# Moving the layer-1 gate-projection weight loads from the sync queue to the scalar queue, and regrouping the semaphores of the gate loads and the output-norm gain

A Trainium2 kernel in raw Bass, reviewed for correctness before it was run.

## The reference

~~~python
import jax, jax.numpy as jnp
from jax import lax
import numpy as np
D_MODEL = 1024
BATCH = 1
SEQ = 256
DEPTH = 2
GRID_W = 64
N_MEM = 256
HEAD_DIM = 64
NORM_EPS = 1e-6
MEM_HEADS = 4
MEM_DIM = MEM_HEADS * HEAD_DIM
MIX_DIM = D_MODEL - MEM_DIM
NA_HEADS = MIX_DIM // HEAD_DIM
NA_WIN_H = 8
NA_WIN_W = 16
NA_QBLK_W = 16
NA_KBLK_W = NA_QBLK_W + NA_WIN_W
NA_IN = 3 * MIX_DIM + MEM_DIM
GLA_HEADS = 4
GLA_DK = MIX_DIM // 2 // GLA_HEADS
GLA_DV = MIX_DIM // GLA_HEADS
GLA_GATE_RANK = 16
GLA_TAU = 16.0
GLA_CHUNK = 64
GLA_IN = 2 * GLA_HEADS * GLA_DK + 2 * MIX_DIM + 2 * GLA_GATE_RANK + MEM_DIM
N_GROUPS = 4
EXPERTS_PER_GROUP = 8
N_EXPERTS = N_GROUPS * EXPERTS_PER_GROUP
TOP_K = 2
EXPERT_FF = 512
MOE_BLOCK = 256
N_NA_LAYERS = (DEPTH + 1) // 2
N_GLA_LAYERS = DEPTH // 2
kernel_name = "hybrid_na_gla_hmoe_encoder"
def rms_norm(x, g):
    xf = x.astype(jnp.float32)
    y = xf * lax.rsqrt(jnp.mean(xf * xf, axis=-1, keepdims=True) + NORM_EPS)
    return (y * g.astype(jnp.float32)).astype(x.dtype)
def neighbourhood_attention(q, k, v, rpb):
    B, T, H, Dh = q.shape
    rows = T // GRID_W
    kh = min(NA_WIN_H, rows)
    ncb = GRID_W // NA_QBLK_W
    n_keys = kh * NA_KBLK_W
    scale = HEAD_DIM ** -0.5
    qcol = np.arange(GRID_W).reshape(ncb, NA_QBLK_W)
    kcol = (np.clip(np.arange(ncb) * NA_QBLK_W - NA_WIN_W // 2, 0, GRID_W - NA_KBLK_W)[:, None]
            + np.arange(NA_KBLK_W))
    cstart = np.clip(qcol - NA_WIN_W // 2, 0, GRID_W - NA_WIN_W)
    col_in = ((kcol[:, None, :] >= cstart[:, :, None])
              & (kcol[:, None, :] < cstart[:, :, None] + NA_WIN_W))
    dcol = np.clip(kcol[:, None, :] - qcol[:, :, None], 1 - NA_WIN_W, NA_WIN_W - 1) + NA_WIN_W - 1
    rstart = np.clip(np.arange(rows) - kh // 2, 0, rows - kh)
    drow = rstart[:, None] + np.arange(kh)[None, :] - np.arange(rows)[:, None] + NA_WIN_H - 1
    bias = rpb.astype(jnp.float32)[:, drow[:, :, None, None, None], dcol[None, None]]
    bias = jnp.where(col_in[None, None, None], bias, -jnp.inf)
    bias = bias.transpose(1, 0, 3, 4, 2, 5).reshape(rows, H, ncb, NA_QBLK_W, n_keys)
    kg = k.reshape(B, rows, GRID_W, H, Dh)
    vg = v.reshape(B, rows, GRID_W, H, Dh)
    qg = q.reshape(B, rows, GRID_W, H, Dh).transpose(1, 0, 2, 3, 4)
    def row_block(args):
        r0, q_row, b_row = args
        def gather(a):
            a = lax.dynamic_slice_in_dim(a, r0, kh, axis=1)[:, :, kcol]
            return a.transpose(0, 2, 1, 3, 4, 5).reshape(B, ncb, n_keys, H, Dh)
        k_blk, v_blk = gather(kg), gather(vg)
        q_blk = q_row.reshape(B, ncb, NA_QBLK_W, H, Dh)
        s = jnp.einsum('bjqhd,bjnhd->bhjqn', q_blk, k_blk,
                       preferred_element_type=jnp.float32) * scale + b_row
        p = jax.nn.softmax(s, axis=-1).astype(v.dtype)
        o = jnp.einsum('bhjqn,bjnhd->bjqhd', p, v_blk)
        return o.reshape(B, GRID_W, H, Dh)
    out = lax.map(row_block, (jnp.asarray(rstart, jnp.int32), qg, bias))
    return out.transpose(1, 0, 2, 3, 4).reshape(B, T, H * Dh)
def gla_chunked(q, k, v, log_a):
    B, T, H, dk = q.shape
    dv = v.shape[-1]
    c = GLA_CHUNK
    n = T // c
    chunk = lambda a: a.reshape(B, n, c, H, a.shape[-1]).transpose(0, 1, 3, 2, 4)
    q, k, v, log_a = chunk(q), chunk(k), chunk(v), chunk(log_a)
    b = jnp.cumsum(log_a, axis=3)
    b_mid = b[:, :, :, c // 2 - 1:c // 2]
    b_last = b[:, :, :, -1:]
    a = jnp.einsum('bnhid,bnhjd->bnhij', q * jnp.exp(b - b_mid), k * jnp.exp(b_mid - b))
    a = jnp.where(jnp.tril(jnp.ones((c, c), dtype=bool)), a, 0.0)
    o_intra = jnp.einsum('bnhij,bnhjv->bnhiv', a, v)
    q_st = jnp.moveaxis(q * jnp.exp(b), 1, 0)
    k_st = jnp.moveaxis(k * jnp.exp(b_last - b), 1, 0)
    v_st = jnp.moveaxis(v, 1, 0)
    dec = jnp.moveaxis(jnp.exp(b_last[:, :, :, 0]), 1, 0)
    def step(S, xs):
        qs, ks, vs, d = xs
        o = jnp.einsum('bhid,bhdv->bhiv', qs, S)
        S = S * d[..., None] + jnp.einsum('bhjd,bhjv->bhdv', ks, vs)
        return S, o
    S0 = jnp.zeros((B, H, dk, dv), jnp.float32)
    _, o_inter = lax.scan(step, S0, (q_st, k_st, v_st, dec))
    o = o_intra + jnp.moveaxis(o_inter, 0, 1)
    return o.transpose(0, 1, 3, 2, 4).reshape(B, T, H, dv)
def gla_mixer(u, gate_up, gate_bias, out_norm):
    B, T, _ = u.shape
    kd = GLA_HEADS * GLA_DK
    q, k, v, g, r_f, r_b, mq = jnp.split(
        u, np.cumsum([kd, kd, MIX_DIM, MIX_DIM, GLA_GATE_RANK, GLA_GATE_RANK]), axis=-1)
    heads = lambda a, d: a.astype(jnp.float32).reshape(B, T, GLA_HEADS, d)
    q = heads(q, GLA_DK) * (GLA_DK ** -0.5)
    k = heads(k, GLA_DK)
    v = heads(v, GLA_DV)
    def log_decay(r, d):
        z = (r @ gate_up[d]).astype(jnp.float32) + gate_bias[d].astype(jnp.float32)
        return heads(jax.nn.log_sigmoid(z) / GLA_TAU, GLA_DK)
    flip = lambda a: a[:, ::-1]
    o_fwd = gla_chunked(q, k, v, log_decay(r_f, 0))
    o_bwd = flip(gla_chunked(flip(q), flip(k), flip(v), flip(log_decay(r_b, 1))))
    o = rms_norm(o_fwd + o_bwd, out_norm).astype(u.dtype).reshape(B, T, MIX_DIM)
    return o * jax.nn.silu(g), mq
def memory_attention(mq, mkv):
    B, T, _ = mq.shape
    q = mq.reshape(B, T, MEM_HEADS, HEAD_DIM)
    k, v = jnp.split(mkv, 2, axis=-1)
    k = k.reshape(B, -1, MEM_HEADS, HEAD_DIM)
    v = v.reshape(B, -1, MEM_HEADS, HEAD_DIM)
    s = jnp.einsum('bthd,bmhd->bhtm', q, k, preferred_element_type=jnp.float32) * (HEAD_DIM ** -0.5)
    p = jax.nn.softmax(s, axis=-1).astype(v.dtype)
    return jnp.einsum('bhtm,bmhd->bthd', p, v).reshape(B, T, MEM_DIM)
def hierarchical_moe(x, w_group, b_group, w_router, b_router, w1, w3, w2):
    B, T, D = x.shape
    xt = x.reshape(-1, D)
    n_tok = xt.shape[0]
    g_prob = jax.nn.softmax((xt @ w_group).astype(jnp.float32) + b_group.astype(jnp.float32), axis=-1)
    g_gate, g_idx = lax.top_k(g_prob, 1)
    e_logits = ((xt @ w_router).astype(jnp.float32) + b_router.astype(jnp.float32)
                ).reshape(n_tok, N_GROUPS, EXPERTS_PER_GROUP)
    e_logits = jnp.take_along_axis(e_logits, g_idx[:, :, None], axis=1)[:, 0]
    top_l, top_i = lax.top_k(e_logits, TOP_K)
    gate = jax.nn.softmax(top_l, axis=-1) * g_gate
    expert = g_idx * EXPERTS_PER_GROUP + top_i
    n_asg = n_tok * TOP_K
    a_exp = expert.reshape(-1)
    a_tok = jnp.repeat(jnp.arange(n_tok, dtype=jnp.int32), TOP_K)
    a_w = gate.reshape(-1)
    order = jnp.argsort(a_exp)
    s_exp = a_exp[order]
    counts = jnp.zeros((N_EXPERTS,), jnp.int32).at[a_exp].add(1)
    padded = (counts + MOE_BLOCK - 1) // MOE_BLOCK * MOE_BLOCK
    start = jnp.cumsum(counts) - counts
    pend = jnp.cumsum(padded)
    pstart = pend - padded
    dest = pstart[s_exp] + jnp.arange(n_asg, dtype=jnp.int32) - start[s_exp]
    n_blocks = -(-n_asg // MOE_BLOCK) + N_EXPERTS
    n_rows = n_blocks * MOE_BLOCK
    row_tok = jnp.full((n_rows,), n_tok, jnp.int32).at[dest].set(a_tok[order])
    row_w = jnp.zeros((n_rows,), x.dtype).at[dest].set(a_w[order].astype(x.dtype))
    block_start = jnp.arange(n_blocks, dtype=jnp.int32) * MOE_BLOCK
    block_exp = jnp.minimum(jnp.sum(block_start[:, None] >= pend[None, :], axis=1), N_EXPERTS - 1)
    x_pad = jnp.concatenate([xt, jnp.zeros((1, D), xt.dtype)], axis=0)
    xb = x_pad[row_tok].reshape(n_blocks, MOE_BLOCK, D)
    def expert_block(args):
        xi, e = args
        return (jax.nn.silu(xi @ w1[e]) * (xi @ w3[e])) @ w2[e]
    yb = lax.map(expert_block, (xb, block_exp)).reshape(n_rows, D)
    y = jnp.zeros((n_tok + 1, D), x.dtype).at[row_tok].add(yb * row_w[:, None])[:n_tok]
    return y.reshape(B, T, D)
def setup_inputs(seed: int = 0) -> dict:
    key = jax.random.key(seed)
    ks = jax.random.split(key, 21)
    nrm = lambda k, shape, s: jax.random.normal(k, shape, jnp.float32) * s
    D = D_MODEL
    return {
        "x": nrm(ks[0], (BATCH, SEQ, D), 1.0),
        "mem": nrm(ks[1], (BATCH, N_MEM, D), 1.0),
        "mem_norm": 1.0 + nrm(ks[2], (D,), 0.02),
        "final_norm": 1.0 + nrm(ks[3], (D,), 0.02),
        "norm_mix": 1.0 + nrm(ks[4], (DEPTH, D), 0.02),
        "norm_ffn": 1.0 + nrm(ks[5], (DEPTH, D), 0.02),
        "w_mem_kv": nrm(ks[6], (DEPTH, D, 2 * MEM_DIM), D ** -0.5),
        "w_out": nrm(ks[7], (DEPTH, D, D), D ** -0.5),
        "na_w_in": nrm(ks[8], (N_NA_LAYERS, D, NA_IN), D ** -0.5),
        "na_rpb": nrm(ks[9], (N_NA_LAYERS, NA_HEADS, 2 * NA_WIN_H - 1, 2 * NA_WIN_W - 1), 0.1),
        "gla_w_in": nrm(ks[10], (N_GLA_LAYERS, D, GLA_IN), D ** -0.5),
        "gla_gate_up": nrm(ks[11], (N_GLA_LAYERS, 2, GLA_GATE_RANK, GLA_HEADS * GLA_DK), GLA_GATE_RANK ** -0.5),
        "gla_gate_bias": nrm(ks[12], (N_GLA_LAYERS, 2, GLA_HEADS * GLA_DK), 0.1),
        "gla_out_norm": 1.0 + nrm(ks[13], (N_GLA_LAYERS, GLA_DV), 0.02),
        "moe_w_group": nrm(ks[14], (DEPTH, D, N_GROUPS), D ** -0.5),
        "moe_b_group": nrm(ks[15], (DEPTH, N_GROUPS), 0.01),
        "moe_w_router": nrm(ks[16], (DEPTH, D, N_EXPERTS), D ** -0.5),
        "moe_b_router": nrm(ks[17], (DEPTH, N_EXPERTS), 0.01),
        "moe_w1": nrm(ks[18], (DEPTH, N_EXPERTS, D, EXPERT_FF), D ** -0.5),
        "moe_w3": nrm(ks[19], (DEPTH, N_EXPERTS, D, EXPERT_FF), D ** -0.5),
        "moe_w2": nrm(ks[20], (DEPTH, N_EXPERTS, EXPERT_FF, D), EXPERT_FF ** -0.5),
    }
def reference(x, mem, mem_norm, final_norm, norm_mix, norm_ffn, w_mem_kv, w_out,
              na_w_in, na_rpb, gla_w_in, gla_gate_up, gla_gate_bias, gla_out_norm,
              moe_w_group, moe_b_group, moe_w_router, moe_b_router, moe_w1, moe_w3, moe_w2):
    B, T, _ = x.shape
    mem_n = rms_norm(mem, mem_norm)
    for i in range(DEPTH):
        h = rms_norm(x, norm_mix[i])
        mkv = mem_n @ w_mem_kv[i]
        j = i // 2
        if i % 2 == 0:
            u = h @ na_w_in[j]
            q, k, v, mq = jnp.split(u, [MIX_DIM, 2 * MIX_DIM, 3 * MIX_DIM], axis=-1)
            hd = lambda a: a.reshape(B, T, NA_HEADS, HEAD_DIM)
            mix = neighbourhood_attention(hd(q), hd(k), hd(v), na_rpb[j])
        else:
            mix, mq = gla_mixer(h @ gla_w_in[j], gla_gate_up[j], gla_gate_bias[j], gla_out_norm[j])
        att = memory_attention(mq, mkv)
        x = x + jnp.concatenate([mix, att], axis=-1) @ w_out[i]
        x = x + hierarchical_moe(rms_norm(x, norm_ffn[i]), moe_w_group[i], moe_b_group[i],
                                 moe_w_router[i], moe_b_router[i], moe_w1[i], moe_w3[i], moe_w2[i])
    return rms_norm(x, final_norm)
_drawn_inputs = setup_inputs
def setup_inputs(seed=0):
    import zlib
    import numpy as np
    out = dict(_drawn_inputs(seed))
    spreads = {}
    factors = {'mem_norm': 8.0,
     'final_norm': 27.043,
     'moe_b_group': 29.672,
     'na_rpb': 4.206,
     'gla_gate_up': 4.6,
     'gla_gate_bias': 8.0,
     'gla_out_norm': 31.44,
     'moe_b_router': 8.0,
     'norm_ffn': 2.672}
    for name, (base, spread) in spreads.items():
        noise = np.random.default_rng([zlib.crc32(name.encode()), seed]).standard_normal(out[name].shape)
        drawn = base * np.exp(spread * noise) if base else spread * noise
        out[name] = __import__('jax').numpy.asarray(drawn.astype(out[name].dtype))
    for name, factor in factors.items():
        out[name] = (out[name] * factor).astype(out[name].dtype)
    return out
~~~

## The kernel before

This version passed the check below.

Parts that the change does not touch are left out, as marked.

~~~python
from contextlib import ExitStack
import concourse.bass as bass
from concourse import mybir
F32 = mybir.dt.float32
I32 = mybir.dt.int32
U32 = mybir.dt.uint32
ALU = mybir.AluOpType
ACT = mybir.ActivationFunctionType
AX_X = mybir.AxisListType.X
P = 128
D = 1024
T = 256
TT = T // P
KC = D // P
EPS = 1e-6
GRID = 64
DH = 64
MIX = 768
NPAIR = 6
MPAIR = 2
RPB_H, RPB_W = 15, 31
NA_DR = 6
HG, DK, DV, CH = 4, 96, 192, 64
NCH = T // CH
NG, EG = 4, 8
NE = NG * EG
FF = 512
E4 = 4
CAP = 32
NQ = NE // E4
SELS = 2 * NQ + 2
FILLS = 12
SLOT = 4096
SLOTS = 11
EXTRA, EXTRA_AT, KEPT = 11, 3, 2240
XSLOTS = 8
PAIRS = NQ // 2
KV_AT, FNORM_AT = 3, 4
ORDER = ((1, 2, 3, 4, 5, 7, 8, 0, 6, 9), (3, 9, 0, 1, 2, 7, 10, 8, 6, 4, 5))
SLICED = [(0,)] + [()] * (NQ - 2) + [(2,)]
LAPS = 2 * FILLS // XSLOTS
PIECES = ((0, 512, 6, (4, 6)), (512, 256, 7, (5, 7)), (768, 256, 3, (0, 1)))
BIG = 1e30
CHOSEN = 1024.0
C_ID, C_ONE, C_TRI, C_IOTA, C_IOTAM, C_THR, C_NAM, C_MF, C_MB = 0, 128, 256, 384, 416, 448, 456, 520, 584
C_END = 648
NBANK = {0: (0, 2), 1: (4, 6), 2: (4, 6), 4: (6, 4)}
SEAM = ((4, 6), (2, 3))
KB, VB, WOB, OB, KSTB = (0, 3), (1, 3), ((0, 2), (4, 2)), (2, 0), (0, 1, 7, 6)
LGB, POSB, CNTB = (4, 6), (5, 7), 2
XS_NTH = {1: 0}
MASKS = 6
HALF, WIDE = MIX // 2, MIX // 2 + 32
HALF_D = D // 2
GAIN = {0: 0, 1: 1, 2: 5, 3: 3, 4: 6}
N1 = NPAIR + MPAIR
SMALL = 16 * 15
GATE_UPS = 16 * 8
GATES = GATE_UPS + 16
def make_consts():
    import numpy as np
    c = np.zeros((P, C_END), np.float32)
    c[:, C_ID:C_ID + P] = np.eye(P)
    c[:, C_ONE:C_ONE + P] = 1.0
    c[:, C_TRI:C_TRI + P] = np.triu(np.ones((P, P)), 1) - CHOSEN * np.eye(P)
    c[:, C_IOTA:C_IOTA + 32] = np.arange(32)
    c[:, C_IOTAM:C_IOTAM + 32] = np.arange(32) - CHOSEN
    c[:, C_THR:C_THR + 8] = CAP * (np.arange(8) + 1)
    col = GRID - 1 - np.arange(P) % GRID
    start = np.clip(col - 8, 0, GRID - 16)
    key = np.arange(GRID)
    inside = (key[None] >= start[:, None]) & (key[None] < start[:, None] + 16)
    c[:, C_NAM:C_NAM + GRID] = np.where(inside, 0.0, -BIG)
    j = np.arange(P) % CH
    i = np.arange(CH)
    c[:, C_MF:C_MF + CH] = i[None] >= j[:, None]
    c[:, C_MB:C_MB + CH] = i[None] <= j[:, None]
    return c
def build(nc, x, mem, mem_norm, final_norm, norm_mix, norm_ffn, w_mem_kv, w_out, na_w_in, na_rpb, gla_w_in,
          gla_gate_up, gla_gate_bias, gla_out_norm, moe_w_group, moe_b_group, moe_w_router, moe_b_router,
          moe_w1, moe_w3, moe_w2, consts, out):
    with ExitStack() as ctx:
        def sb(name, shape, dt=F32):
            return ctx.enter_context(nc.sbuf_tensor(name, shape, dt))
        def sem(name):
            return ctx.enter_context(nc.semaphore(name))
# ... lines 87 to 116 left out
        ps = ctx.enter_context(nc.psum_tensor("ps", [P, 8, 512], F32))
# ... lines 118 to 148 left out
        asum = cut(ring, 10 * SLOT + 2048, HG, TT, CH)
        state = [[cut(work, (3 * d + i) * HG * DV, HG, DV, parts=DK) for i in range(3 - d)] for d in range(2)]
        state[1].append(cut(ring, 10 * SLOT + 2560, HG, DV, parts=DK))
        gnorm = cut(ring, 10 * SLOT + 3328, DV)
        gup = wlog[:, 0].rearrange("p k n -> p (k n)")[:, 0:2 * DK]
        ks = cut(tail, 0, 2, HG * T, parts=DK)
# ... lines 155 to 334 left out
        def expert_fills(l, n_fills, pre):
# ... lines 336 to 341 left out
            return slots, there
        fills0, there0 = expert_fills(0, NQ * FILLS + 1, PRE0)
        landed_v1 = [[(ring_in[EXTRA], count[EXTRA] + 32), (ring_in[6], count[6] + 32)], (ring_in[1], count[1] + 16)]
        landed_mq1 = (ring_in[0], count[0] + 16)
# ... lines 346 to 348 left out
        for slot, n in ((EXTRA, 2), (6, 3), (3, 8), (9, 4), (0, 1), (1, 1), (2, 2), (4, 1)):
            count[slot] += 16 * n
        fills1, there1 = expert_fills(1, NQ * FILLS, PRE1)
        free0 = {7: (at_o, N1), 8: (at_o, N1), 1: (ring_used, 3), 2: (ring_used, 3), 3: (ring_used, 4), 4: (ring_used, 5),
                 5: (ring_used, 6), 0: (ring_used, PRE0 - 1), 6: (ring_used, PRE0), 9: (rt_mm, 2)}
# ... lines 354 to 367 left out
        class Extra:
# ... lines 369 to 373 left out
            def used(self, pair, n):
                return pair * (2 * FILLS) + (XSLOTS + n)
            def more_pieces(self, c):
                return 0
# ... lines 378 to 380 left out
        def first_fill(l, g):
            return g * FILLS + (l == 0 and g >= KV_AT)
        w1v = [moe_w1[l].rearrange("e (p k) f -> p e (k f)", k=KC) for l in range(2)]
        w3v = [moe_w3[l].rearrange("e (p k) f -> p e (k f)", k=KC) for l in range(2)]
# ... lines 385 to 388 left out
        def small_loads():
            loads = [(gcol[:, 3, :], norm_mix[1].rearrange("(k p) -> p k", p=P))]
            for l in range(2):
                loads += [(gcol[:, 2 + 2 * l, :], norm_ffn[l].rearrange("(p k) -> p k", k=KC)),
                          (gcol[:, 5 + l, :], norm_ffn[l].rearrange("(k p) -> p k", p=P)),
                          (wlog[:, l, :, 0:NG], moe_w_group[l].rearrange("(k p) n -> p k n", p=P)),
                          (wlog[:, l, :, NG:NG + NE], moe_w_router[l].rearrange("(k p) n -> p k n", p=P)),
                          (rbias[:, l, 0:NG], moe_b_group[l:l + 1, :].to_broadcast([P, NG])),
                          (rbias[:, l, NG:NG + NE], moe_b_router[l:l + 1, :].to_broadcast([P, NE]))]
            assert SMALL == 16 * (len(loads) + 2)
            return loads
        def gate_loads():
            return [
                (gup[32 * h + 16 * d:32 * h + 16 * d + 16, d * DK:(d + 1) * DK], gla_gate_up[0, d][:, h * DK:(h + 1) * DK])
# ... lines 403 to 405 left out
        def _(sp):
# ... lines 407 to 415 left out
            def load(rn, slot, l, g, f, sliced):
                w, i = f // 4, f % 4
                whole = (w1v, w3v, w2v)[w][l]
                if w in sliced:
                    dst = slot_view(slot).rearrange("p (e n) -> p e n", e=E4)
                    src = whole[:, bass.ds(g * E4, E4), i * 1024:i * 1024 + 1024]
                else:
                    dst = slot_view(slot).unsqueeze(1)
                    src = whole[:, bass.ds(g * E4 + i, 1), :]
                sp.dma_start(dst, src).then_inc(rn.ring_in[slot], 16)
            def further(l, n0):
                sp.wait_ge(rt_n, l + 1)
                lo, hi = rounds(sp, l)
                with sp.If(hi > lo):
                    sp.wait_ge(ring_used, main[l].used(0, n0))
                    with sp.Fori(lo, hi) as r:
                        with sp.Fori(0, PAIRS) as pair:
                            for s in range(2):
                                for f in range(FILLS):
                                    n = s * FILLS + f
                                    slot, _ = extra.fill(0, n)
                                    sp.wait_ge(more_used, extra.used(r * PAIRS + pair, n - XSLOTS + 1))
                                    load(extra, slot, l, pair * 2 + s, f, ())
                    sp.wait_ge(again[l], 3)
                    sp.sem_inc(sp_spare, 1)
            def experts(l):
                for g in range(NQ):
                    n0 = first_fill(l, g)
                    if g == NQ - 1:
                        further(l, n0)
                    if l == 0 and g == KV_AT:
                        free(0, n0 - 1)
                        sp.dma_start(kvw[1], rows(w_mem_kv[1], 256, 512)).then_inc(ring_in[kv_slot], 16)
                    order = [f for f in range(FILLS)]
                    if (l, g) == (1, 0):
                        order = [f for f in order if f != EXTRA_AT]
                        order.insert(EXTRA_AT + 3, EXTRA_AT)
                    for f in order:
                        if l == 0 and g == 0 and main[0].slots[f] == 7:
                            sp.wait_ge(at_tr, N1)
                            sp.wait_ge(s_memT, 1)
                            sp.dma_start(kw1, rows(w_mem_kv[1], 0, 256)).then_inc(ring_in[EXTRA], 16)
                        if l == 0 and g == 0 and f == FILLS - 1:
                            sp.wait_ge(s_gup0, 1)
                            for dst, src in gate_loads():
                                sp.dma_start(dst, src).then_inc(s_gate, 16)
                        free(l, n0 + f)
                        if g == NQ - 1 and f >= FILLS - 2:
                            slot, half = main[l].slots[n0 + f], f - (FILLS - 2)
                            dst = half_columns(slot)
                            src = w2v[l][:, g * E4:g * E4 + E4, 2 * D:4 * D].rearrange("p e (j n) -> p j e n", j=2)
                            for i in ((0,), (1, 2))[half]:
                                c0, n, _, _ = PIECES[i]
                                for j in range(2):
                                    there = ring_in[slot] if j == 1 and i != 1 else piece_in[i]
                                    sp.dma_start(dst[:, j, :, c0 - 512 * half:c0 - 512 * half + n],
                                                 src[:, j, :, c0:c0 + n]).then_inc(there, 16)
                            continue
                        load(main[l], main[l].slots[n0 + f], l, g, f, SLICED[g])
            sp.sem_inc(more_used, XSLOTS)
            for half in range(2):
                k = slice(4 * half, 4 * half + 4)
                sp.dma_start(kvw[0][:, k, 0:256], rows(w_mem_kv[0], 0, 256)[:, k, :]).then_inc(ring_in[(8, 0)[half]], 16)
            sp.dma_start(kvw[0][:, :, 256:512], rows(w_mem_kv[0], 256, 512)).then_inc(s_memv, 16)
            sp.dma_start(xres[:], x[0].rearrange("(a p) d -> p a d", p=P)).then_inc(s_x, 16)
            sp.dma_start(cst[:, 256:C_END], consts[:, 256:C_END]).then_inc(s_cst2, 16)
            sp.dma_start(mqw0, rows(win0, 3 * MIX, 3 * MIX + 256)).then_inc(ring_in[2], 16)
            sp.dma_start(vw0, rows(win0, 2 * MIX, 3 * MIX)).then_inc(ring_in[1], 16)
            for q in range(NPAIR // 2):
                for t in range(2):
                    c0 = t * MIX + q * 2 * P
                    sp.dma_start(qkw2[q][t], rows(win0, c0, c0 + 2 * P)).then_inc(ring_in[3 + q], 16)
                if q == 0:
                    for r in range(2):
                        for i in range(NA_DR):
                            src = bass.AP(tensor=na_rpb.tensor,
                                          offset=na_rpb.offset + (i + 5 - r) * RPB_W + 15 - (GRID - 1),
                                          ap=[[1, GRID], [RPB_H * RPB_W, 2 * NPAIR], [1, GRID]])
                            sp.dma_start(rpbt[64 * r:64 * r + 64, :, i, :], src).then_inc(s_rpb, 16)
            sp.dma_start(wow[0][1], wo_src[0][1]).then_inc(ring_in[6], 16)
            with nc.allow_non_contiguous_dma(reason="gains and 768 gate biases, feature on the partition"):
                for dst, src in small_loads():
                    sp.dma_start(dst, src).then_inc(s_small, 16)
                for d in range(2):
                    sp.dma_start(gbias[:, d, :], gla_gate_bias[0, d].rearrange("(h p) -> p h", p=DK)).then_inc(s_small, 16)
            sp.wait_ge(ring_used, 1)
            sp.dma_start(wow[0][0], wo_src[0][0]).then_inc(ring_in[0], 16)
            experts(0)
            def last_use(slot):
                n = max(i for i in range(len(fills0)) if fills0[i] == slot)
                return PRE0 + n + 1
            sp.wait_ge(ring_used, last_use(6))
            for half in range(2):
                k, there = slice(4 * half, 4 * half + 4), ring_in[(EXTRA, 6)[half]]
                sp.dma_start(vw1[0][:, k, 0:HALF], chunk_rows(win1, MIX, MIX + HALF)[:, k, :]).then_inc(there, 16)
                sp.dma_start(vw1[0][:, k, HALF:WIDE], chunk_rows(win1, 3 * MIX, 3 * MIX + 32)[:, k, :]).then_inc(there, 16)
            sp.wait_ge(ring_used, last_use(0))
            sp.dma_start(mqw1, chunk_rows(win1, 3 * MIX + 32, 3 * MIX + 288)).then_inc(ring_in[0], 16)
            sp.wait_ge(ring_used, max(last_use(3), last_use(9)))
            for t in range(2):
                for j in range(3):
                    slot = 3 if 3 * t + j < 4 else 9
                    for c0, w0, n in ((0, j * DK, DK), (DK, 3 * DK + 32 * j, 32)):
                        sp.dma_start(qkw1[t][j][:, :, c0:c0 + n],
                                     chunk_rows(win1, t * HG * DK + w0, t * HG * DK + w0 + n)).then_inc(ring_in[slot], 16)
            sp.wait_ge(ring_used, max(last_use(0), last_use(1), last_use(2)))
            sp.dma_start(vw1[1], chunk_rows(win1, MIX + HALF, 2 * MIX)).then_inc(ring_in[1], 16)
            for half in range(2):
                c0 = 2 * MIX + half * HALF
                sp.dma_start(gw1[half], chunk_rows(win1, c0, c0 + HALF)).then_inc(ring_in[2], 16)
            sp.wait_ge(ring_used, last_use(4))
            sp.dma_start(wow[1][1], wo_src[1][1]).then_inc(ring_in[4], 16)
            sp.wait_ge(v_mm, 1 + TT)
            sp.dma_start(wow[1][0], wo_src[1][0]).then_inc(ring_in[6], 16)
            sp.dma_start(gnorm, gla_out_norm[0:1, :].to_broadcast([P, DV])).then_inc(s_gate, 16)
            experts(1)
            sp.wait_ge(fin_first, 1)
            sp.wait_ge(fin_ready, 2)
            sp.dma_start(out[0, 0:P, :], fin[:, 0, :]).then_inc(s_out, 16)
            sp.wait_ge(s_out, 32)
        @block.gpsimd
        def _(pool):
            pool.wait_ge(s_cst2, 16)
            pool.wait_ge(s_rbc0, 2)
            pool.wait_ge(ring_used, 1)
            nc.gpsimd.tensor_tensor(memT, memT, rbc0.unsqueeze(1).to_broadcast([P, KC, T]), ALU.mult).then_inc(s_memT, 1)
            pool.wait_ge(s_rpb, 16 * 2 * NA_DR)
            rows_of = rpbt.rearrange("p h i c -> p (h i) c")
            for part in range(MASKS):
                n = 2 * NPAIR * NA_DR // MASKS
                nc.gpsimd.tensor_tensor(rows_of[:, part * n:(part + 1) * n, :], rows_of[:, part * n:(part + 1) * n, :],
                                        cst[:, C_NAM:C_NAM + GRID].unsqueeze(1).to_broadcast([P, n, GRID]),
                                        ALU.add).then_inc(s_mask, 1)
            pool.wait_ge(first.sel_ready, 1)
            nc.gpsimd.memset(gup, 0.0).then_inc(s_gup0, 1)
            pool.wait_ge(first.added, NQ * 4 + 2)
            kc = ks.rearrange("p d (n c) -> p d n c", c=CH)
            nc.gpsimd.memset(ks, 1.0).then_inc(resets, 1)
            pool.wait_ge(resets, 1)
            nc.gpsimd.memset(kc[:, 0, :, 0:1], 0.0).then_inc(resets, 1)
            nc.gpsimd.memset(kc[:, 1, :, CH - 1:CH], 0.0).then_inc(resets, 1)
        @block.tensor
        def _(pe):
            def arrived(a):
                pe.wait_ge(*a)
            def keep_warm(n, bank):
                for _ in range(n):
                    pe.matmul(ps[:, bank, :], ident, cst[:, 0:512], start=True, stop=True)
            def transpose_half(i, src, a, bank, half):
                for k in range(4 * half, 4 * half + 4):
                    feature = src[:, a, k::KC] if i < 2 else src[:, a, k * P:(k + 1) * P]
                    t = pe.transpose(ps[:, bank, (k % 4) * P:(k % 4) * P + P], feature, ident)
                return t
            def transpose_tile(i, src, a, bank):
                transpose_half(i, src, a, bank, 0)
                transpose_half(i, src, a, bank + 1, 1).then_inc(n_tr, 1)
            def transposes(i, src):
                for a in range(TT):
                    pe.wait_ge(n_xs, TT * XS_NTH[i] + a + 1)
                    transpose_tile(i, src, a, NBANK[i][a])
            def mem_k(l):
                w = kvw[0] if l == 0 else kw1
# ... lines 578 to 582 left out
                for k0 in (0, 4):
                    if l == 0 and k0 == 4:
                        arrived(landed_kv0[1])
                        pe.wait_ge(n_hTa, TT)
# ... lines 587 to 591 left out
            def mem_v(l):
# ... lines 593 to 599 left out
                else:
                    slot, there = main[0].fill(0, KV_AT * FILLS)
                    pe.wait_ge(ring_in[slot], there)
                for a in range(TT):
                    if l == 0 and a == 1:
                        transposes(1, xs)
                    for k in range(KC):
# ... lines 607 to 659 left out
            def logits(l, a, ks):
                for k in ks:
                    if a == 1 and k == 0:
                        pe.wait_ge(n_half, l + 1)
                    elif k == 0 or (a == 1 and k == 4):
                        pe.wait_ge(n_hT, TT * (2 * l + 2) + a + 1)
                    t = pe.matmul(ps[:, LGB[l], a * 64:a * 64 + NG + NE], hTs[l][:, k, a * P:(a + 1) * P], wlog[:, l, k, :],
# ... lines 667 to 886 left out
            for p in range(NPAIR):
# ... lines 888 to 904 left out
                if p >= 1:
                    pe.wait_ge(at_oT, n - 1)
                    weighted(n - 1, pT0, v_na(p - 1))
            pe.wait_ge(s_cst2, 16)
            arrived(landed_wo0[0])
            arrived(landed_wo0[1])
# ... lines 911 to 962 left out
            pe.wait_ge(r_cp, 1)
            pe.wait_ge(s_gate, GATE_UPS)
            for d in range(2):
                for h in range(HG):
# ... lines 967 to 1100 left out
        def _(act_e):
# ... lines 1102 to 1143 left out
            def copy_kv(l):
                if l == 0:
# ... lines 1146 to 1150 left out
                    return
                act_e.wait_ge(ring_used, main[0].used(0, KV_AT * FILLS + 1))
                nc.scalar.copy(vm[l].rearrange("p a n -> p (a n)"), ps[:, VB[l], :]).then_inc(kv_cp, 1)
                act_e.wait_ge(kv_cp, 3 + 1)
# ... lines 1155 to 1159 left out
            def exps(l, n, prob, raw):
                act_e.wait_ge(at_mx, n + 1)
                for h in range(2):
                    for a in range(TT):
                        i = 2 * h + a
                        src = ps[:, 2 + h, a * T:(a + 1) * T] if raw else prob[:, h, a, :]
                        nc.scalar.activation(prob[:, h, a, :], src, ACT.Exp, bias=st[:, 40 + i:41 + i],
                                             scale=tok_q[:, a:a + 1] if l else DH ** -0.5 if raw else 1.0,
                                             accum_out=st[:, 44 + i:45 + i]).then_inc(at_ex, 1)
# ... lines 1169 to 1196 left out
            def quad(rn, c, pick_count, pair, n0, halves, last_of=None):
                if pick_count is None and c == 0:
                    keep_k1()
                for half in range(2 if pick_count is not None else 0):
# ... lines 1201 to 1227 left out
            def further(l):
                act_e.wait_ge(rt_n, l + 1)
                lo, hi = rounds(act_e, l)
                with act_e.If(hi > lo):
                    with act_e.Fori(lo, hi) as r:
                        with act_e.Fori(0, PAIRS) as pair:
                            for s in range(2):
                                quad(extra, r * NQ + pair * 2 + s, r * NQ + pair * 2 + s, r * PAIRS + pair, s * FILLS,
                                     r * NQ + pair * 2 + (s + 1))
                    act_e.wait_ge(again[l], 3)
            def experts(l):
                for g in range(NQ):
                    if l == 0 and g == KV_AT:
                        copy_kv(1)
                    if l == 1 and g == 1:
                        act_e.dma_start(fnorm[0:1, :], final_norm.rearrange("(o d) -> o d", o=1)).then_inc(s_fn, 16)
                    if l == 1 and g == FNORM_AT:
                        act_e.wait_ge(s_fn, 16 + 1)
                        for half in range(2):
# ... lines 1247 to 1273 left out
            nc.scalar.copy(mqT0.rearrange("p m t -> p (m t)"), ps[:, 2, :]).then_inc(mq_cp, 1)
            for m in range(MPAIR):
                exps(0, m, prob0, True)
                if m == 0:
                    act_e.wait_ge(v_mm, 1)
                else:
                    act_e.wait_ge(ring_used, 3)
                nc.scalar.copy(v0[:, m, :].rearrange("p (b n) -> p b n", b=2), ps[:, 0:2, 0:384]).then_inc(v_cp, 1)
                copy_pT(0, m, pT0)
                if m == 0:
                    copy_o(0, 0, 6)
            for p in range(NPAIR):
                n = MPAIR + p
                if p % 2 == 0:
                    act_e.wait_ge(qk_mm, p // 2 + 1)
                else:
                    act_e.wait_ge(ring_used, 3 + (p + 1) // 2)
                nc.scalar.copy(by_row(qk[:, p % 2, 0, :]), by_row(ps[:, p % 2, 0:T])[:, :, ::-1]).then_inc(qk_cp, 1)
                nc.scalar.copy(qk[:, p % 2, 1, :], ps[:, p % 2, T:2 * T]).then_inc(qk_cp, 1)
                if p >= 1:
                    copy_pT(0, n - 1, pT0)
                copy_o(0, n - 1, p - 1 if p >= 1 else 7)
                exps(0, n, prob0, False)
            copy_pT(0, N1 - 1, pT0)
            copy_o(0, N1 - 1, NPAIR - 1)
            table(ACT.Sqrt)
            norm(2)
            route(0)
            experts(0)
            for a in range(TT):
                act_e.wait_ge(n_trh, 2 + a)
                four_columns(3, a, 0, SEAM[0][a], hT1)
            second_halves(0)
            act_e.wait_ge(s_tok1, 1)
            def copy_v1(half, a):
                nc.scalar.mul(v1[:, a, half * HALF:half * HALF + HALF], ps[:, a, 0:HALF], tok_v[:, a:a + 1]).then_inc(v_cp, 1)
            for a in range(TT):
                act_e.wait_ge(v_mm, 1 + a + 1)
                nc.scalar.mul(rk1[:, a, :], ps[:, a, HALF:WIDE], tok_r[:, a:a + 1]).then_inc(rk_cp, 1)
                copy_v1(0, a)
            act_e.wait_ge(rk_tr, 1)
            nc.scalar.copy(rT, ps[:, 7, 0:T]).then_inc(r_cp, 1)
            act_e.wait_ge(ring_used, B1 + 1)
            nc.scalar.copy(mqT1.rearrange("p m t -> p (m t)"), ps[:, 5, :]).then_inc(mq_cp, 1)
            act_e.wait_ge(l_na, 1)
            nc.scalar.activation(ki, ki, ACT.Exp).then_inc(l_ex, 1)
            act_e.wait_ge(l_ex, 1)
            nc.scalar.activation(ki, ki, ACT.Ln, bias=1.0).then_inc(l_ln, 1)
            def copy_qk(j):
                if j < 2:
                    act_e.wait_ge(gq_mm, j + 1)
                else:
                    act_e.wait_ge(ring_used, B1 + 3)
                for dst, src in ((slice(0, DK), slice(0, DK)), (slice(32 * j, 32 * j + 32), slice(DK, P))):
                    h = j if dst.start == 0 and dst.stop == DK else HG - 1
                    nc.scalar.mul(qT[dst, h, :], ps[src, 4 + j, 0:T], DK ** -0.5).then_inc(gq_cp, 1)
                    nc.scalar.copy(kT[dst, h, :], ps[src, 4 + j, T:2 * T]).then_inc(gq_cp, 1)
            copy_qk(0)
            copy_qk(1)
# ... lines 1333 to 1368 left out
            for a in range(TT):
# ... lines 1370 to 1373 left out
                for h in range(HG):
                    i = HG * a + h
                    nc.scalar.activation(sqj[:, i * DV:(i + 1) * DV], ps[:, OB[a] + h // 2, (h % 2) * DV:(h % 2 + 1) * DV],
                                         ACT.Square, accum_out=st[:, 64 + i:65 + i]).then_inc(o_sq, 1)
                act_e.wait_ge(o_var, a + 1)
# ... lines 1379 to 1396 left out
        def _(dve):
            V = nc.vector
# ... lines 1399 to 1412 left out
            def columns(i, a, hdst):
                dve.wait_ge(n_tr, TT * i + a + 1)
                b, nb = NBANK[i][a], 1 if i == 0 else 2
                V.tensor_tensor(hdst[:, 0:4 * nb, a * P:(a + 1) * P],
                                ps[:, b:b + nb, :].rearrange("p b (k t) -> p (b k) t", t=P),
                                gcol[:, GAIN[i], 0:4 * nb].unsqueeze(2).to_broadcast([P, 4 * nb, P]), ALU.mult).then_inc(n_hT, 1)
            def scale_tokens(i, dst):
                for a in range(TT):
                    V.tensor_scalar(dst[:, a, :], norm_src(i)[:, a, :], tile_scale(i, a), None, ALU.mult).then_inc(n_xs, 1)
            def softmax_max(l, n, prob, raw):
                dve.wait_ge(at_sc, n + 1)
                if raw:
# ... lines 1425 to 1428 left out
                    else:
                        V.tensor_tensor(st[:, 40:44].rearrange("p (h a) -> p h a", h=2),
                                        st[:, 36:40].rearrange("p (h a) -> p h a", h=2),
                                        tok_max.unsqueeze(1).to_broadcast([P, 2, TT]), ALU.mult).then_inc(at_mx, 1)
                    return
                for h in range(2):
# ... lines 1435 to 1440 left out
            def softmax_div(l, n, prob):
                dve.wait_ge(at_ex, 4 * (n + 1))
                link(V.reciprocal(st[:, 60:64], st[:, 44:48]))
                V.tensor_tensor(prob.rearrange("p h a k -> p (h a) k"), prob.rearrange("p h a k -> p (h a) k"),
                                st[:, 60:64].unsqueeze(2).to_broadcast([P, 4, T]), ALU.mult).then_inc(at_p, 1)
            def choose(l, a, rms):
                vals, lgg, lge = lg[:, a, :], lg[:, a, 0:NG], lg[:, a, NG:NG + NE]
# ... lines 1448 to 1462 left out
            def place(l, a, done):
                dve.wait_ge(rt_p, 3 * l + a + 1)
                at = ps[:, POSB[l], a * NE:(a + 1) * NE]
                V.tensor_tensor(sel[:, a], iotam.unsqueeze(1).to_broadcast([P, E4, CAP]),
                                at[:, 0:E4].unsqueeze(2).to_broadcast([P, E4, CAP]), ALU.is_equal).then_inc(done, 1)
                link(V.tensor_copy(ppos[:, a, 0:NE], at))
            def add_and_route(l):
# ... lines 1470 to 1536 left out
            def quad(rn, l, c, pair, n0, g, sel_count, pos, begin=False, last=False):
# ... lines 1538 to 1563 left out
                for i, (c0, n, _, banks) in enumerate(pieces):
                    for a in range(TT):
                        cols = xres[:, a, c0:c0 + n]
                        dve.wait_ge(rn.sig.scattered, base + 2 * i + a + 1)
                        V.tensor_tensor(cols, cols, ps[:, banks[a], 0:n], ALU.add).then_inc(rn.sig.added, 1)
                    if last and l == 1 and i == 0:
                        dve.wait_ge(s_fn, 16 + 3)
                        for a in range(TT):
# ... lines 1572 to 1574 left out
            def further(l):
                dve.wait_ge(rt_n, l + 1)
                lo, hi = rounds(dve, l)
                with dve.If(hi > lo):
                    V.tensor_copy(pposx, ppos).then_inc(again[l], 1)
                    dve.wait_ge(again[l], 1)
                    with dve.Fori(lo, hi) as r:
# ... lines 1582 to 1585 left out
                        with dve.Fori(0, PAIRS) as pair:
                            for s in range(2):
                                quad(extra, l, r * NQ + pair * 2 + s, r * PAIRS + pair, s * FILLS, pair * 2 + s,
                                     r * SELS + pair * 4 + (2 + 2 * s), pposx)
                    select(ppos, again[l], NQ - 1)
# ... lines 1591 to 1610 left out
            V.tensor_tensor(kTm0, ps[:, KB[0], :].rearrange("p (m t) -> p m t", m=MPAIR),
                            rbc0.unsqueeze(1).to_broadcast([P, MPAIR, T]), ALU.mult).then_inc(kv_cp, 1)
            for a in range(TT):
                columns(1, a, hT0)
            for n in range(MPAIR):
                softmax_max(0, n, prob0, True)
                softmax_div(0, n, prob0)
            dve.wait_ge(s_cst2, 16)
            dve.wait_ge(s_mask, MASKS)
            for n in range(MPAIR, N1):
# ... lines 1621 to 1624 left out
            for a in range(TT):
                dve.wait_ge(n_tr, TT * 3 + a + 1)
                V.tensor_tensor(hT1[:, 4:KC, a * P:(a + 1) * P], ps[:, SEAM[1][a], :].rearrange("p (k t) -> p k t", t=P),
                                gcol[:, GAIN[3], 4:KC].unsqueeze(2).to_broadcast([P, 4, P]), ALU.mult).then_inc(n_hT, 1)
            norm_scale(3)
            link(V.tensor_scalar(tok_q, tok_r, DH ** -0.5, None, ALU.mult))
            link(V.tensor_scalar(tok_max, tok_r, -DH ** -0.5, None, ALU.mult))
            link(V.tensor_tensor(tok_v, tok_r, tok_r, ALU.mult))
            V.tensor_scalar(tok_o, tok_v, 1.0 / DV, None, ALU.mult).then_inc(s_tok1, 1)
            dve.wait_ge(z_mm, 1)
            for d in range(2):
                V.tensor_tensor(qs[:, d].rearrange("p (h t) -> p h t", t=T),
                                ps[0:DK, 0:HG, d * T:d * T + T],
                                gbias[:, d, :].unsqueeze(2).to_broadcast([DK, HG, T]), ALU.add).then_inc(z_sb, 1)
            dve.wait_ge(z_sb, 2)
            V.scalar_tensor_tensor(ki, qs, -1.0, qs, ALU.mult, ALU.min).then_inc(l_na, 1)
# ... lines 1641 to 1648 left out
            MID, LAST = (CH // 2 - 1, CH // 2), (CH - 1, 0)
            for d in range(2):
                b = chunked(bcum, d)
                V.tensor_tensor(chunked(qi, d), b, b[:, :, MID[d]:MID[d] + 1].to_broadcast([DK, HG * NCH, CH]),
                                ALU.subtract).then_inc(d_mid, 1)
            for d in range(2):
                b = chunked(bcum, d)
                V.tensor_tensor(chunked(ks, d), b[:, :, LAST[d]:LAST[d] + 1].to_broadcast([DK, HG * NCH, CH]), b,
                                ALU.subtract).then_inc(d_last, 1)
            softmax_max(1, N1, prob1, True)
# ... lines 1659 to 1669 left out
            softmax_max(1, N1 + 1, prob1, True)
            times(qs, qT, 1, q_st)
            softmax_div(1, N1 + 1, prob1)
            dve.wait_ge(at_o, N1 + 2)
            for d in range(2):
                dve.wait_ge(a_mm, d + 1)
                link(V.tensor_tensor(amask[:, d].rearrange("p h a c -> p (h a) c"),
                                     ps[:, 2 + d, :].rearrange("p (h c) -> p h c", c=CH),
                                     cst[:, (C_MF, C_MB)[d]:(C_MF, C_MB)[d] + CH].unsqueeze(1).to_broadcast([P, HG * TT, CH]),
                                     ALU.mult))
            V.tensor_tensor(asum, amask[:, 0], amask[:, 1], ALU.add).then_inc(a_cp, 1)
            def new_state(i):
                step, d = i // 2, i % 2
                n = step if d == 0 else NCH - 1 - step
                dve.wait_ge(u_mm, i + 1)
                u = ps[0:DK, 4 + 2 * d:6 + 2 * d, 0:2 * DV].rearrange("p b (h v) -> p b h v", h=2)
                if step == 0:
                    V.tensor_copy(state[d][step].rearrange("p (b h) v -> p b h v", h=2), u).then_inc(u_st, 1)
                    return
                dve.wait_ge(u_st, i - 1)
                for h in range(HG):
                    ins = V.scalar_tensor_tensor(state[d][step][:, h, :], state[d][step - 1][:, h, :],
                                                 st_dec[:, d, h * NCH + n:h * NCH + n + 1], u[:, h // 2, h % 2, :],
                                                 ALU.mult, ALU.add)
                ins.then_inc(u_st, 1)
            def gate(half):
                dve.wait_ge(g_ex, half + 1)
                dve.wait_ge(s_gate, GATES)
                c = slice(half * HALF, half * HALF + HALF)
                for a in range(TT):
                    link(V.scalar_tensor_tensor(g1[:, a, c], g1[:, a, c], tok_r[:, a:a + 1], sig1[:, a, c], ALU.mult, ALU.mult))
                rows_of = g1[:, :, c].rearrange("p a (h v) -> p a h v", v=DV)
                link(V.tensor_tensor(rows_of, rows_of,
                                     gnorm.unsqueeze(1).unsqueeze(1).to_broadcast([P, TT, 2, DV]), ALU.mult))
            new_state(0)
            new_state(1)
            gate(0)
            for i in range(2, 6):
                new_state(i)
            gate(1)
            for a in range(TT):
                dve.wait_ge(o_sq, HG * (a + 1))
                V.tensor_scalar(st[:, 72 + HG * a:76 + HG * a], st[:, 64 + HG * a:68 + HG * a], tok_o[:, a:a + 1], EPS,
                                ALU.mult, ALU.add).then_inc(o_var, 1)
                dve.wait_ge(o_sd, a + 1)
                link(V.reciprocal(st[:, 88 + HG * a:92 + HG * a], st[:, 80 + HG * a:84 + HG * a]))
                o = ps[:, OB[a]:OB[a] + 2, 0:2 * DV].rearrange("p b (h v) -> p b h v", h=2)
                r = st[:, 88 + HG * a:88 + HG * a + HG].rearrange("p (b h) -> p b h", h=2)
                link(V.tensor_tensor(sig1[:, a].rearrange("p (b h v) -> p b h v", b=2, h=2), o,
                                     r.unsqueeze(3).to_broadcast([P, 2, 2, DV]), ALU.mult))
                V.tensor_tensor(g1[:, a, :], g1[:, a, :], sig1[:, a, :], ALU.mult).then_inc(o_mix, 1)
            add_and_route(1)
            experts(1)
            for a in range(TT):
                dve.wait_ge(n_sd, TT * 5 + a + 1)
# ... lines 1725 to 1729 left out
def kernel(**inputs):
# ... lines 1731 to 1737 left out
    for name in NAMES:
        a = np.ascontiguousarray(data[name])
        arrays[f"in_{name}"] = a
        args.append(nc.dram_tensor(f"in_{name}", a.shape, mybir.dt.from_np(a.dtype), kind="ExternalInput").ap())
    o = nc.dram_tensor("out_0", (1, T, D), F32, kind="ExternalOutput").ap()
# ... lines 1743 to 1745 left out
NAMES = ["x", "mem", "mem_norm", "final_norm", "norm_mix", "norm_ffn", "w_mem_kv", "w_out", "na_w_in", "na_rpb",
         "gla_w_in", "gla_gate_up", "gla_gate_bias", "gla_out_norm", "moe_w_group", "moe_b_group", "moe_w_router",
         "moe_b_router", "moe_w1", "moe_w3", "moe_w2", "consts"]
~~~

## The change

The eight small DMAs that bring `gla_gate_up` into `gup` leave the sync engine's expert-weight stream, so that stream no longer stops to issue them. The scalar engine issues them between `norm(2)` and `route(0)`, once GpSimd has cleared `gup`. With the gate loads on another queue, `s_gate` counts only those eight transfers. The `gnorm` broadcast moves to `s_cst2`, whose second increment the gating code on VectorE now awaits.

~~~diff
--- before.py
+++ after.py
@@ -55,9 +55,8 @@
 GAIN = {0: 0, 1: 1, 2: 5, 3: 3, 4: 6}
 N1 = NPAIR + MPAIR
 SMALL = 16 * 15
 GATE_UPS = 16 * 8
-GATES = GATE_UPS + 16
 def make_consts():
     import numpy as np
     c = np.zeros((P, C_END), np.float32)
     c[:, C_ID:C_ID + P] = np.eye(P)
@@ -454,12 +453,8 @@
                         if l == 0 and g == 0 and main[0].slots[f] == 7:
                             sp.wait_ge(at_tr, N1)
                             sp.wait_ge(s_memT, 1)
                             sp.dma_start(kw1, rows(w_mem_kv[1], 0, 256)).then_inc(ring_in[EXTRA], 16)
-                        if l == 0 and g == 0 and f == FILLS - 1:
-                            sp.wait_ge(s_gup0, 1)
-                            for dst, src in gate_loads():
-                                sp.dma_start(dst, src).then_inc(s_gate, 16)
                         free(l, n0 + f)
                         if g == NQ - 1 and f >= FILLS - 2:
                             slot, half = main[l].slots[n0 + f], f - (FILLS - 2)
                             dst = half_columns(slot)
@@ -526,9 +521,9 @@
             sp.wait_ge(ring_used, last_use(4))
             sp.dma_start(wow[1][1], wo_src[1][1]).then_inc(ring_in[4], 16)
             sp.wait_ge(v_mm, 1 + TT)
             sp.dma_start(wow[1][0], wo_src[1][0]).then_inc(ring_in[6], 16)
-            sp.dma_start(gnorm, gla_out_norm[0:1, :].to_broadcast([P, DV])).then_inc(s_gate, 16)
+            sp.dma_start(gnorm, gla_out_norm[0:1, :].to_broadcast([P, DV])).then_inc(s_cst2, 16)
             experts(1)
             sp.wait_ge(fin_first, 1)
             sp.wait_ge(fin_ready, 2)
             sp.dma_start(out[0, 0:P, :], fin[:, 0, :]).then_inc(s_out, 16)
@@ -1297,8 +1292,11 @@
             copy_pT(0, N1 - 1, pT0)
             copy_o(0, N1 - 1, NPAIR - 1)
             table(ACT.Sqrt)
             norm(2)
+            act_e.wait_ge(s_gup0, 1)
+            for dst, src in gate_loads():
+                act_e.dma_start(dst, src).then_inc(s_gate, 16)
             route(0)
             experts(0)
             for a in range(TT):
                 act_e.wait_ge(n_trh, 2 + a)
@@ -1693,9 +1691,9 @@
                                                  ALU.mult, ALU.add)
                 ins.then_inc(u_st, 1)
             def gate(half):
                 dve.wait_ge(g_ex, half + 1)
-                dve.wait_ge(s_gate, GATES)
+                dve.wait_ge(s_cst2, 16 * 2)
                 c = slice(half * HALF, half * HALF + HALF)
                 for a in range(TT):
                     link(V.scalar_tensor_tensor(g1[:, a, c], g1[:, a, c], tok_r[:, a:a + 1], sig1[:, a, c], ALU.mult, ALU.mult))
                 rows_of = g1[:, :, c].rearrange("p a (h v) -> p a h v", v=DV)
~~~

## The check

The check is the build for the chip, then a run in the instruction-level simulator with its race detector on. The run must end, and the outputs must be finite and agree with the reference within bounds. The ways it can end:

A. it passes
B. a data race: two accesses to the same memory (SBUF, PSUM or DRAM) that nothing orders, a PSUM bank conflict among them
C. a semaphore race: a wait that different increments can meet, or an increment or clear that is not ordered with a wait and can change what the wait sees
D. deadlock or hang: instructions wait on each other for ever, whether the build finds the cycle, the simulator stops, or the run times out
E. NaN or inf turns up in an output or on the way
F. wrong values: finite, but they differ from the reference by more than the check allows
G. a read of memory that was never written or still holds another tile's data, or an access out of bounds
H. the build refuses the kernel: no space, an operand or instruction that the hardware rules do not allow, or a check of the builder such as low-precision accumulation
I. the chip stops the program with an error

## The review, before the run

**Risk 1: the new wait in ScalarE's stream.** `act_e.wait_ge(s_gup0, 1)` now stands before `route(0)`.
- The chain behind it is `pool.wait_ge(first.sel_ready, 1)`, then `nc.gpsimd.memset(gup, 0.0).then_inc(s_gup0, 1)`. `sel_ready` appears to be the `done` argument of VectorE's `place`.
- `place` waits on `rt_p` from TensorE, which needs `choose` and both `logits` tiles. If any link needs ScalarE's `route(0)`, or VectorE waits for a `route(0)` result before its first `place`, the kernel hangs. The body of `route` is not shown, so this can only be argued.
- Logits need `n_hT` and `n_half`. `n_hT` comes from VectorE's `columns`. `n_half` rises once per layer, while ScalarE's `four_columns` runs twice at the seam, so `n_half` is probably a VectorE increment.
- `choose(l, a, rms)` takes the rms. Its square root belongs to `norm(2)`, which is issued before the new wait.
- Choosing a group and two experts needs only maxima and comparisons. Exponentials are needed for gate weights, and those are not needed until scatter.
- `place` writes `sel` from `iotam` and PSUM positions alone. One increment of `sel_ready` suffices, since the threshold is 1.
- GpSimd's earlier waits (`s_cst2`, `s_rbc0`, `ring_used`, `s_rpb`) concern layer-0 attention and are long met.

The likely result is a delay of `route(0)`, not a cycle.

**`gup` / `wlog[:, 0]`.** The region is 192 of the 288 words holding layer-0 router weights. The order is logits reads, `sel_ready`, memset, `s_gup0`, ScalarE DMA, `s_gate`, TensorE read. Memset timing is unchanged, and the DMA issuer itself waits on `s_gup0`. Destinations `32 * h + 16 * d` are eight disjoint bands of 16 partitions, with contiguous rows of 96 floats.

**`s_gate`.** Four heads by two directions give 8 × 16 = 128 = `GATE_UPS`, so TensorE's `pe.wait_ge(s_gate, GATE_UPS)` needs all eight. Leaving `gnorm` here would have been dangerous: a sync-queue increment could replace a missing one from the scalar queue. The change removes it. The constant `GATES` goes together with its only visible use.

**`s_cst2`.** The constants load brings it to 16 and `gnorm` to 32. VectorE waits for `16 * 2`, which needs both. Could `gnorm` meet one of the older waits for 16?
- Sync issues `gnorm` after `sp.wait_ge(v_mm, 1 + TT)`, in layer 1.
- TensorE passed `pe.wait_ge(s_cst2, 16)` before the layer-0 output projection, earlier in its own order.
- VectorE passed its wait before neighbourhood attention.
- GpSimd's wait precedes `s_memT`, which sync still awaits before loading `kw1`.

The visible waits for 16 are therefore ordered before the second increment.

**Sync stream.** Removing the `s_gup0` wait at `f == FILLS - 1` loses no visible protection for the slots. Each load still calls `free(l, n0 + f)`. `f = FILLS - 1` itself reuses one of layer 0's slots, after the experts have begun.

**`gnorm` buffer.** Address, issue point and reader are unchanged. Only the semaphore differs, and VectorE still waits before reading. VectorE no longer waits for the `gup` transfers, but it does not read `gup` in `gate`.

**DMA legality.** These are plain fp32 DRAM-to-SBUF copies from ScalarE, which already issues the `fnorm` load. The Trainium skill ("DMA: Bandwidth & Descriptors") lists plain loads on this engine as hardware-generated. `gate_loads` is defined in `build`'s scope, outside the engine blocks.

**Numerics.** The data and arithmetic are the same.

**Least trusted place:** the position of `act_e.wait_ge(s_gup0, 1)` ahead of `route(0)`. It is safe only if VectorE reaches its first `place` without ScalarE's routing output.

A 0.65, B 0.03, C 0.05, D 0.23, E 0.005, F 0.01, G 0.01, H 0.01, I 0.005.

Forecast: A.

## The result

The version passed the check. It also gave the right result on a Trainium2 chip.

## An earlier try

An earlier version of this change failed with a semaphore race:

~~~text
SemaphoreRace: PE (I-3041) waits for semaphore $110 gate_weights_in >= 128, which can be met by Activation (I-5085) (incremented it to 16), Activation (I-5086) (incremented it to 32), Activation (I-5087) (incremented it to 48), Activation (I-5088) (incremented it to 64), Activation (I-5089) (incremented it to 80), Activation (I-5090) (incremented it to 96), Activation (I-5091) (incremented it to 112), Activation (I-5092) (incremented it to 128) and also by Activation (I-5086) (incremented it to 32), Activation (I-5087) (incremented it to 48), Activation (I-5088) (incremented it to 64), Activation (I-5089) (incremented it to 80), Activation (I-5090) (incremented it to 96), Activation (I-5091) (incremented it to 112), Activation (I-5092) (incremented it to 128), SP (I-511) (incremented it to 144): on hardware the wait may pass after either.
~~~

From that version to this one:

~~~diff
--- before.py
+++ after.py
@@ -50,19 +50,18 @@
 LGB, POSB, CNTB = (4, 6), (5, 7), 2
 XS_NTH = {1: 0}
 MASKS = 6
 HALF, WIDE = MIX // 2, MIX // 2 + 32
 HALF_D = D // 2
 GAIN = {0: 0, 1: 1, 2: 5, 3: 3, 4: 6}
 N1 = NPAIR + MPAIR
 SMALL = 16 * 15
 GATE_UPS = 16 * 8
-GATES = GATE_UPS + 16
 def make_consts():
     import numpy as np
     c = np.zeros((P, C_END), np.float32)
     c[:, C_ID:C_ID + P] = np.eye(P)
     c[:, C_ONE:C_ONE + P] = 1.0
     c[:, C_TRI:C_TRI + P] = np.triu(np.ones((P, P)), 1) - CHOSEN * np.eye(P)
     c[:, C_IOTA:C_IOTA + 32] = np.arange(32)
     c[:, C_IOTAM:C_IOTAM + 32] = np.arange(32) - CHOSEN
     c[:, C_THR:C_THR + 8] = CAP * (np.arange(8) + 1)
@@ -517,19 +516,19 @@
             sp.wait_ge(ring_used, max(last_use(0), last_use(1), last_use(2)))
             sp.dma_start(vw1[1], chunk_rows(win1, MIX + HALF, 2 * MIX)).then_inc(ring_in[1], 16)
             for half in range(2):
                 c0 = 2 * MIX + half * HALF
                 sp.dma_start(gw1[half], chunk_rows(win1, c0, c0 + HALF)).then_inc(ring_in[2], 16)
             sp.wait_ge(ring_used, last_use(4))
             sp.dma_start(wow[1][1], wo_src[1][1]).then_inc(ring_in[4], 16)
             sp.wait_ge(v_mm, 1 + TT)
             sp.dma_start(wow[1][0], wo_src[1][0]).then_inc(ring_in[6], 16)
-            sp.dma_start(gnorm, gla_out_norm[0:1, :].to_broadcast([P, DV])).then_inc(s_gate, 16)
+            sp.dma_start(gnorm, gla_out_norm[0:1, :].to_broadcast([P, DV])).then_inc(s_cst2, 16)
             experts(1)
             sp.wait_ge(fin_first, 1)
             sp.wait_ge(fin_ready, 2)
             sp.dma_start(out[0, 0:P, :], fin[:, 0, :]).then_inc(s_out, 16)
             sp.wait_ge(s_out, 32)
         @block.gpsimd
         def _(pool):
             pool.wait_ge(s_cst2, 16)
             pool.wait_ge(s_rbc0, 2)
@@ -1687,19 +1686,19 @@
                     return
                 dve.wait_ge(u_st, i - 1)
                 for h in range(HG):
                     ins = V.scalar_tensor_tensor(state[d][step][:, h, :], state[d][step - 1][:, h, :],
                                                  st_dec[:, d, h * NCH + n:h * NCH + n + 1], u[:, h // 2, h % 2, :],
                                                  ALU.mult, ALU.add)
                 ins.then_inc(u_st, 1)
             def gate(half):
                 dve.wait_ge(g_ex, half + 1)
-                dve.wait_ge(s_gate, GATES)
+                dve.wait_ge(s_cst2, 16 * 2)
                 c = slice(half * HALF, half * HALF + HALF)
                 for a in range(TT):
                     link(V.scalar_tensor_tensor(g1[:, a, c], g1[:, a, c], tok_r[:, a:a + 1], sig1[:, a, c], ALU.mult, ALU.mult))
                 rows_of = g1[:, :, c].rearrange("p a (h v) -> p a h v", v=DV)
                 link(V.tensor_tensor(rows_of, rows_of,
                                      gnorm.unsqueeze(1).unsqueeze(1).to_broadcast([P, TT, 2, DV]), ALU.mult))
             new_state(0)
             new_state(1)
             gate(0)
~~~

## Which parts matter

Each of these was run through the same check:

- the change without its part at lines 458 to 461 (from `if l == 0 and g == 0 and f == FILLS - 1:`) of the kernel before: failed with a data race ("RaceCondition: Single-core race (core 0) / WRITE(wlog) without proper synchronization with prior op WRITE(wlog) that updates gate_weights_in to 16, but this WRITE only waited on gate_weights_in >= 0. Both are SDMA packets (numbered per (queue, engine) ring, over the whole run, in the order their producers registered them): prior is packets on HWDGE queue of SP (qSPDynamicHW) engines 0,1,2,3,4,5,6,7,8,9,10,11,12,13,14,15 (#56 on engine 0); current is packets on HWDGE queue of Activation (qActDynamicHW) engines 0,1,2,3,4,5,6,7,8,9,10,11,12,13,14,15 (#3 on ")
- the change without its part at lines 530 to 530 (from `sp.dma_start(gnorm, gla_out_norm[0:1, :].to_broadcast([P, DV])).then_i`) of the kernel before: failed with a semaphore race ("SemaphoreRace: PE (I-3041) waits for semaphore $110 gate_weights_in >= 128, which can be met by Activation (I-5085) (incremented it to 16), Activation (I-5086) (incremented it to 32), Activation (I-5087) (incremented it to 48), Activation (I-5088) (incremented it to 64), Activation (I-5089) (incremented it to 80), Activation (I-5090) (incremented it to 96), Activation (I-5091) (incremented it to 112), Activation (I-5092) (incremented it to 128) and also by Activation (I-5086) (incremented it to 32), Activation (I-5087) (incremented it to 48), Activation ")
- the change without its part at lines 1301 to 1301 (from `route(0)`) of the kernel before: deadlocked ("DeadlockException: Deadlock detected! / simulate(): machine quiescent with 53 timeline(s) still parked — deadlock: /   core 0 I-3041: parked on DeviceAcquire { device: Engine { engine: PE, component: WAIT_STAGE }, role: OTHER, parts: DeviceParts { mask: 65535, mode: 0 } }")

## Why

The version passes the check, and it also gave the right result on a Trainium2 chip. Four places carried the risk.

**The count on `s_gate`.** ScalarE issues eight loads, four heads by two directions, each `.then_inc(s_gate, 16)`. They sum to 128, which is `GATE_UPS`. TensorE's `pe.wait_ge(s_gate, GATE_UPS)` guards the read of `gup`. Since nothing else now adds to `s_gate`, 128 means that all eight landed.

The small slip is to leave `gnorm` on `s_gate`. The sync engine issues it after `sp.wait_ge(v_mm, 1 + TT)`, and no line makes that wait for TensorE's `s_gate` wait. Then 128 has two makings: eight scalar loads, or seven of them plus `gnorm`.

The earlier try failed on this. The tool lists I-5085 to I-5092 as one set, then I-5086 to I-5092 with `SP (I-511)` as the other. The run without the part at line 530 gave the same semaphore race. In the version before the change all nine transfers came from the sync engine, and the check accepted that. The report came with splitting the issuers; that the check accepted the old form does not show it safe on a chip, where transfers from one issuing engine need not complete in order either.

**The new home of `gnorm`.** `s_cst2` gets 16 from the constants and 16 from `gnorm`, and VectorE waits for `16 * 2`, which needs both. TensorE's `pe.wait_ge(s_cst2, 16)` precedes its layer-1 value matmuls in its own stream. The sync engine needs those matmuls for `v_mm` at `1 + TT`, so the second increment comes after that wait has passed. Both transfers leave from the sync engine. Keeping VectorE's wait at 16 would have left its read of `gnorm` unguarded by this semaphore (not run alone).

**The writes to `gup`.** `gup` is a view of `wlog[:, 0]`, which holds the layer-0 router weights. The visible order is `pool.wait_ge(first.sel_ready, 1)`, the memset with `.then_inc(s_gup0, 1)`, `act_e.wait_ge(s_gup0, 1)`, the eight loads, then TensorE's wait. The memset keeps its place, so the protection of the router weights depends on `sel_ready`, as before the change.

The same loads must not stand unordered on both engines. With the part at lines 458 to 461 left out, the sync engine kept its loads beside ScalarE's. The run reported `WRITE(wlog) without proper synchronization with prior op WRITE(wlog)`, one on the SP queue and one on the Activation queue.

With the part at line 1301 left out, neither engine issues them. TensorE's wait stands in layer 1, after `pe.wait_ge(r_cp, 1)`. The increments it needs should come from ScalarE's loads, which stand earlier, between `norm(2)` and `route(0)` of layer 0. With those gone nothing raises `s_gate`, so TensorE waits for a producer that does not exist. The report names I-3041 on PE as parked, the number that the semaphore-race report gives to this wait. That is a missing producer, not a cycle.

**ScalarE's wait before `route(0)`.** ScalarE stops until GpSimd has cleared `gup`, and GpSimd stops until `sel_ready`. This would be a cycle if `sel_ready` needed anything from ScalarE's `route(0)`. The passing run shows that it does not.

**What stays open.** The bodies of `route`, `choose` and the rest of that chain are left out, so the exact path to `sel_ready` is not shown. Removing the `s_gup0` wait alone was not run. Nothing shown gives timings, so whether the move helps speed is not settled.

## On a chip

This version was also run on a Trainium2 chip and gave the right result, so speed stays open, and one correct run does not cover every completion order of transfers issued from two queues. The Trainium skill's "DMA: Bandwidth & Descriptors" says that completion is not FIFO even per issuing engine and that transfers in flight on one semaphore can fill each other's count. The full-sum waits (128 on `s_gate`, 32 on `s_cst2`) rest on the code and do not depend on that order.

## The review in hindsight

The forecast was right. The deciding step on semaphores was the sentence "a sync-queue increment could replace a missing one from the scalar queue". It describes the failure of the earlier try and of the run without line 530 exactly, and the review matched it with the count 8 × 16 = 128.

The place it trusted least, ScalarE's wait before `route(0)`, was argued from what the router's choice needs: norm, logits, comparisons, positions, and no exponentials. It said openly that the body of `route` was not visible, and 0.23 for a deadlock was a fair price for that. The pass bears out the conclusion, though not each step of the argument.

One real gap is in the ordering of the old `s_cst2` waits. For VectorE the review says only that it "passed its wait before neighbourhood attention", with no link to the sync engine's `gnorm`. A link can be partly read: VectorE writes part of `hT1` after that wait in its own stream and raises `n_hT`, TensorE's layer-1 value matmuls (left out of the listing) should need those features, and the sync engine awaits those matmuls through `v_mm`.

The review also did not ask why the old shared count on `s_gate` had been accepted when all nine transfers came from the sync engine.

## What to carry to other kernels

When some of the transfers that share a semaphore move to another issuing engine, list every increment of that semaphore and ask whether each wait can be met by two different sets. Here a ninth increment from the old queue made a wait for 128 ambiguous, and moving it to another semaphore, whose older waits for 16 had to be checked in turn, cured it. Ask the same where all transfers stay on one engine, since they need not complete in order there either. Move the issue as one step: keeping it on both engines gave a data race, and dropping it from both left a wait with no producer. For a wait added to an engine's stream, trace whether its producer needs anything that this engine does later.
